# A change to a kernel

A Trainium2 kernel in raw Bass. Each change is traced through the code before it is run; then its result is given, and at the end why.

## The inputs

From the reference program:

~~~python
D_MODEL = 1024
BATCH = 1
SEQ = 512
DEPTH = 1
GRID_W = 64
CTX_LEN = 256
RET_HEADS = 4
RET_DK = 128
RET_DV = 128
RET_CHUNK = 128
WIN_HEADS = 8
WIN_KV_HEADS = 2
WIN_HEAD_DIM = 64
WINDOW = 128
WIN_BLOCK = 128
NA_HEADS = 8
NA_HEAD_DIM = 64
NA_ROWS_MAX = 8
NA_COLS = 16
N_EXPERTS = 16
EXPERT_HIDDEN = 1024
CAPACITY_FACTOR = 2
N_BRANCHES = 3
N_MOD = 6
ROPE_BASE = 10000.0
EPS = 1e-6
NEG_INF = -1e30
RET_QK = RET_HEADS * RET_DK
RET_V = RET_HEADS * RET_DV
WIN_Q = WIN_HEADS * WIN_HEAD_DIM
WIN_KV = WIN_KV_HEADS * WIN_HEAD_DIM
NA_W = NA_HEADS * NA_HEAD_DIM
IN_SPLITS = (('q_r', RET_QK), ('k_r', RET_QK), ('v_r', RET_V), ('g_r', RET_V),
             ('q_w', WIN_Q), ('k_w', WIN_KV), ('v_w', WIN_KV),
             ('q_n', NA_W), ('k_n', NA_W), ('v_n', NA_W),
             ('gates', N_BRANCHES * D_MODEL))
IN_COLS = 2 * RET_QK + 2 * RET_V + WIN_Q + 2 * WIN_KV + 3 * NA_W + N_BRANCHES * D_MODEL
KV_NAMES = ('k_r', 'v_r', 'k_w', 'v_w', 'k_n', 'v_n')
def setup_inputs(seed=0):
    out = dict(first_inputs(seed))
    for name, value in second_inputs(seed + 1).items():
        if name != "x":
            out[name + "_2"] = value
    return out
def setup_inputs(seed=0):
    import zlib
    import numpy as np
    out = dict(_drawn_inputs(seed))
    spreads = {}
    factors = {'b_mod': 2.985,
     'g_mix': 7.649,
     'g_ffn': 7.759,
     'ret_gn': 8.0,
     'win_sink': 8.0,
     'na_rpb': 8.0,
     'mla_q_norm_2': 8.0,
     'mla_kv_norm_2': 6.026,
     'gla_af_b_2': 5.416,
     'gla_ab_b_2': 5.725,
     'pool_scale_2': 4.481,
     'gla_af_w2_2': 3.973,
     'gla_ab_w2_2': 3.941,
     'gla_norm_2': 4.794}
    for name, (base, spread) in spreads.items():
        noise = np.random.default_rng([zlib.crc32(name.encode()), seed]).standard_normal(out[name].shape)
        drawn = base * np.exp(spread * noise) if base else spread * noise
        out[name] = jnp.asarray(drawn.astype(out[name].dtype))
    for name, factor in factors.items():
        out[name] = (out[name] * factor).astype(out[name].dtype)
    return out
~~~

## The kernel

This version passes the check below. Parts that the changes do not touch are left out, as marked.

~~~python
import concourse.bass as bass
from concourse import mybir
from contextlib import ExitStack
import numpy as np
P = 128
D = 1024
KT = D // P
CTX, SEQ = 256, 512
TOK = CTX + SEQ
TT = TOK // P
EPS = 1e-6
NE, CAP, FF = 16, 64, 1024
# ... lines 13 to 19 left out
ALL = ((0, 384), (384, 384))
# ... lines 21 to 24 left out
B2 = dict(q=0, kv=256, kr=384, mgate=416, px=928, pgate=1440, gq=1952, gk=2208, gv=2464, af=2976,
# ... lines 26 to 28 left out
OWN_CHUNKS = (range(TT), range(2, TT))
# ... lines 30 to 32 left out
def stream_plan():
    def cols(w, lead, name, c0, n):
        return [((name, t), w, lead, None, np.arange(c0 + t * P, c0 + t * P + P)) for t in range(n)]
    def rhs(w, lead, name, c0, n, per=2):
# ... lines 37 to 41 left out
    def mod2(l, b):
        return rhs("mod_w_2", (l,), (("mod2", l), b), b * D, D, per=1)
# ... lines 44 to 55 left out
    for f in range(0, KT, 2):
        for b, w, rows in ((0, "w_ret", None), (1, "w_win", win_rows), (2, "w_na", None)):
            for g in (f, f + 1):
                c0 = B1["gates"] + b * D + g * P
# ... lines 60 to 64 left out
        for kind in ("exp_gate", "exp_up", "exp_down"):
            both = [rhs("w_" + kind, (0, 2 * j + e), (kind, j, e), 0, FF, per=1) for e in (0, 1)]
            out += [tile for k in range(KT) for tile in (both[0][k], both[1][k])]
    for l in LAYERS:
        w = "w_in_2"
        out += cols(w, (l,), ("gq", l), B2["gq"], 2) + cols(w, (l,), ("gk", l), B2["gk"], 2)
        out += rhs(w, (l,), ("gv", l), B2["gv"], 512)
        small = np.full(P, -1)
        small[0:16] = B2["af"] + np.arange(16)
        small[32:48] = B2["ab"] + np.arange(16)
# ... lines 75 to 99 stand in the diff
def is_split(name):
# ... lines 101 to 103 left out
def is_modulation(name):
    kind = name[0] if isinstance(name[0], tuple) else (name[0],)
# ... lines 106 to 128 left out
def constants():
# ... lines 130 to 175 left out
        "t_count": np.broadcast_to(inv_count.reshape(1, -1), (P, 4 * TOK)).astype(f),
# ... lines 177 to 182 stand in the diff
    n = np.arange(P)
# ... lines 184 to 194 left out
def program(nc, dram, scratch, out):
# ... lines 196 to 212 left out
    with ExitStack() as ctx:
# ... lines 214 to 217 left out
        Hhi, Hlo = (ctx.enter_context(nc.sbuf_tensor(n, [P, KT * TOK], f32r))[:, :].rearrange("p (k t) -> p k t", k=KT)
# ... lines 219 to 228 left out
        with nc.sbuf_tensor("arena", [P, ARENA], f32) as arena:
# ... lines 230 to 234 left out
        def sem(name):
            if name not in sems:
                sems[name] = ctx.enter_context(nc.semaphore(name))
            return sems[name]
# ... lines 239 to 246 left out
        psum_full = sem("psum_full")
        group_no = {}
        def cols(*name):
            g = group_no[name]
            return psum[:, (g % 3) * 1024:(g % 3) * 1024 + 1024]
# ... lines 252 to 254 left out
        def Pm(name):
            a, b = PCOL[name]
            return par[:, a:b]
        def area(at, n):
            assert at + n <= ARENA, (at, n, ARENA)
            return arena[:, at:at + n]
        def split(ap, **kw):
            (k, v), = kw.items()
            return ap.rearrange(f"p ({k} n) -> p {k} n", **kw)
        def bank_view(ps, chunks):
            if chunks is ALL:
                return split(ps, a=2)[:, :, 0:384]
            return ps[:, 0:SEQ]
        def tok_view(ap, chunks):
            if chunks is ALL:
                return split(ap, a=2)
            return ap[:, CTX:TOK]
# ... lines 272 to 277 left out
        cond2 = split(small[:, 136:152], a=KT)
# ... lines 279 to 296 left out
        var = small[:, 436:460]
        rstd = small[:, 460:484]
# ... lines 299 to 305 left out
            def next(self, name, n=1):
                self.seen[name] = self.seen.get(name, 0) + n
                return sem(name), self.at(self.seen[name], name)
            def upto(self, name, total):
                self.seen[name] = max(total, self.seen.get(name, 0))
                return sem(name), self.at(total, name)
            def sig(self, name, n=1):
                self.made[name] = self.made.get(name, 0) + n
                self.last = (sem(name), self.made[name], name)
                return sem(name), n
            def read(self, *name):
                g = group_no[name]
                self.last = (psum_free[g % 3], g // 3 + 1, "slot")
                return psum_free[g % 3], 1
            def own(self):
                s, v, key = self.last
                return s, self.at(v, key)
            def written(self, *name):
                return psum_full, self.at(group_no[name] + 1, "groups")
            def taken(self, *name):
                g = group_no[name]
                return psum_free[g % 3], self.at(g // 3 + 1, "slot")
# ... lines 328 to 366 left out
        MRG = 9216
        mSG = split(area(MRG, 4 * TOK), a=4)
# ... lines 369 to 374 left out
        def branch_low(key, b, t, whole=arena_parts):
# ... lines 376 to 392 left out
        def gate_slot(f, b, g):
            return (3 * f + 2 * b + g - f) % 4
# ... lines 395 to 423 left out
        YG, YM, YP = (split(area(i * 3072, 3072), a=4) for i in range(3))
        G = 3072
# ... lines 426 to 432 left out
        gKT = area(G + 17152, 3072)
        def gChunk(i):
            at = G + 13056 + 4096 * i
            return (split(area(at, 512), a=4), split(area(at + 512, 512), a=4),
# ... lines 437 to 445 stand in the diff
        MW = M + 15360
        mCos, mSin = area(MW, 512), area(MW + 512, 512)
        mRaw = split(area(G + 21760, 2 * TOK), a=2)
# ... lines 449 to 461 stand in the diff
        pair_base = {n: sum(4 * len(ATT[m]) for m in PASSES[:i]) for i, n in enumerate(PASSES)}
# ... lines 463 to 476 left out
        def _(pe):
# ... lines 478 to 524 left out
            def project_tile(tile, name, chunks, first=False, src=(Hhi, Hlo), ready="hidden_ready"):
                hi, lo = weight_parts(*tile)
                ps = group(*name)
                for k in range(KT):
                    if first:
                        pe.wait_ge(*E.next(ready))
                    for n, (w, h) in enumerate(part_products(split(hi, a=KT), split(lo, a=KT), src)):
                        for ci, (c0, cn) in enumerate(chunks):
                            ins = mm(ps[:, ci * 512:ci * 512 + cn], w[:, k, :], h[:, k, c0:c0 + cn],
                                     k == 0 and n == 0, k == KT - 1 and n == 2)
                            if k == 0 and n == 0 and ci == 0:
                                refill(ins)
                ins.then_inc(psum_full, 1)
                split_reader.append((psum_full, state["g"]))
                done()
# ... lines 540 to 561 left out
            def modulation_sums(name, b, c):
                ps = group(name, "row", b)
                if state["owed"] and (name, b) != ("mod1", 1):
                    refill(mm(ps[0:2, 512:513], C("ident")[:, 0:2], C("ident")[:, 0:1], True, True))
                for k in range(KT):
                    w = weights((name, b), k)
                    for g in range(4):
                        ins = mm(ps[32 * g:32 * g + 2, 0:256], c[:, k, :], w[:, g * 256:(g + 1) * 256],
                                 k == 0, k == KT - 1)
                        if g == 0:
                            refill(ins)
                    done()
                ins.then_inc(psum_full, 1)
# ... lines 575 to 582 left out
            def token_sums(name, srcs, tiles):
                ps = group("stat", name)
                for i, src in enumerate(srcs):
                    for t in tiles:
                        at = i * TT + t
                        ins = mm(ps[:, at:at + 1], src[:, t * P:(t + 1) * P], C("ones")[:, 0:1], True, True)
                ins.then_inc(psum_full, 1)
            def spread(name, col, tiles):
                ps = group("rstd", name)
                for t in tiles:
                    ins = mm(ps[:, t * P:(t + 1) * P], rstd[:, col + t:col + t + 1].to_broadcast([P, P]),
                             C("ident"), True, True)
                ins.then_inc(psum_full, 1)
# ... lines 596 to 672 left out
            def merge(key, chunks, ys, tags, src0=0):
# ... lines 674 to 680 stand in the diff
                                project(("branch", key, b, g), w[:, :, i * P:(i + 1) * P], ys[b], 4, chunks,
                                        src0=src0)
                            done()
                            continue
# ... lines 685 to 985 left out
            for l in LAYERS:
# ... lines 987 to 996 left out
                for d in range(2):
                    for t in range(2):
                        ps = group("decay", l, d, t)
                        for ci, (c0, n) in enumerate(ALL):
                            ins = mm(ps[:, ci * 512:ci * 512 + n], w2[32 * d:32 * d + 16, t * P:(t + 1) * P],
# ... lines 1002 to 1013 stand in the diff
# ... lines 1014 to 1020 left out
# ... lines 1021 to 1026 stand in the diff
                    for cp in range(3):
# ... lines 1028 to 1039 left out
                for c in OWN_CHUNKS[l]:
# ... lines 1041 to 1043 left out
                    for d in range(2):
                        for t in range(2):
                            for s in range(4):
                                at = ((2 * d + t) * 4 + s) * 64
# ... lines 1048 to 1053 stand in the diff
                        hp = 64 * (h % 2)
                        terms = [(gV[:, c, h * P:(h + 1) * P], gAT[:, h * P:(h + 1) * P])]
                        for d in range(2):
                            if c != SCAN[d][0]:
                                terms.append((gS[hp:hp + 64, d, c, h // 2, :],
                                              QI[hp:hp + 64, 2 * d + h // 2, :]))
                        for n, (a, b) in enumerate(terms):
# ... lines 1061 to 1084 stand in the diff
                    done()
                w = weights("ukv", l)
                kv1 = mKV.rearrange("p (a n) -> p a n", a=1)
                for h in range(8):
                    project(("uk", l, h), w[:, h * 64:(h + 1) * 64].rearrange("p (a n) -> p a n", a=1),
                            kv1, 1, ALL, M=64)
# ... lines 1091 to 1112 left out
                mla_value = lambda t, hh, kt: mV[:, kt, (2 * t + hh) * 64:(2 * t + hh) * 64 + 64]
# ... lines 1114 to 1124 stand in the diff
                    ps = group("mixed", l, g)
                    for ci, (c0, n) in enumerate(own):
                        ins = mm(ps[:, ci * 512:ci * 512 + n], w[:, g, :], pO[:, g, c0:c0 + n], True, True)
# ... lines 1128 to 1136 left out
        def _(act):
# ... lines 1138 to 1151 left out
            def root(name, pick):
                act.wait_ge(*E.own())
                act_(tick[:, 7:8], C("eps"), ACT.Sqrt)
                act.wait_ge(*E.taken("stat", name))
                act_(pick(rstd), pick(var), ACT.Sqrt).then_inc(*E.sig("std_ready"))
            def pick_tokens(c0, n):
                return lambda a: a[:, c0:c0 + n]
            def pick_heads(t0, t1):
                return lambda a: split(a, h=4)[:, :, t0:t1]
            ahead_of = dict(owed=0, passed=0)
            def high():
                i = E.made.get("high_written", 0)
                if i in after_modulation[ahead_of["passed"]:]:
                    ahead_of["owed"] += 1
                    return
                n = split_tiles[i]
                act.wait_ge(*arrived(n))
                if i >= 2:
                    act.wait_ge(*split_reader[i - 2])
                act_(parts[:, i % 2, 0, :], tile_at(n), ACT.Copy).then_inc(*E.sig("high_written"))
            def high_again():
                ahead_of["passed"] += 1
                owed, ahead_of["owed"] = ahead_of["owed"], 0
                for _ in range(owed):
                    high()
            def modulation_rows(name, b):
                act.wait_ge(*E.written(name, "row", b))
                ps = cols(name, "row", b)
                for g in range(4):
                    ins = act_(modRow[name, b][0:2, g * 256:(g + 1) * 256], ps[32 * g:32 * g + 2, 0:256], ACT.Copy)
                ins.then_inc(*E.read(name, "row", b))
# ... lines 1183 to 1199 left out
            def evac(name, dst, chunks=None, n=None, func=ACT.Copy, rows=(0, P), ahead=False, **kw):
                if ahead:
                    high()
                act.wait_ge(*E.written(*name))
                ps = cols(*name)[rows[0]:rows[1], :]
                src = ps[:, 0:n] if chunks is None else bank_view(ps, chunks)
                act_(dst, src, func, **kw).then_inc(*E.read(*name))
            def attention(name, pw, y, col0, sink=False, before=None):
                pP, pT = pw
                us = units(ATT[name])
                nq, base = len(ATT[name]), pair_base[name]
                def exps(i):
                    t, hh, qi = us[i]
                    L, _ = spans(name, qi)
# ... lines 1214 to 1235 left out
                for i in range(len(us)):
# ... lines 1237 to 1240 left out
                    if i % 2:
# ... lines 1242 to 1244 left out
                        if base + i // 2 > 1:
                            act.wait_ge(*E.upto("outputs_done", base + i // 2 - 1))
                        act_(pT[:, i % 4, 0:n], ps[:, 0:n], ACT.Copy).then_inc(*E.read("T", name, i))
                collect(3)
            def gates(key, chunks):
                base = E.seen.get("merged_ready", 0)
                if key != 0:
                    act.wait_ge(*E.next("branches_ready", 4))
                for b in parted(key):
                    for t in range(4):
                        act_(branch_high(key, b, t), branch_whole(key, b, t), ACT.Copy)\
                            .then_inc(*E.sig("branch_high"))
# ... lines 1257 to 1262 stand in the diff
                            evac(("gate", key, b, g), tok_view(mSG[:, gate_slot(f, b, g), :], chunks),
                                 chunks, func=ACT.Sigmoid)
                        if b in parted(key):
                            high()
                act.wait_ge(*E.upto("merged_ready", base + KT))
# ... lines 1268 to 1271 left out
            act_(cond.rearrange("p a b -> p (a b)"), Pm("cond"), ACT.Silu).then_inc(*E.sig("cond_ready"))
            act_(cond2.rearrange("p a b -> p (a b)"), Pm("cond2"), ACT.Silu).then_inc(*E.sig("cond2_ready"))
            act_(lt1, Pm("decay"), ACT.Abs).then_inc(*E.sig("act_step"))
            act.wait_ge(*E.own())
            act_(lt2, lt1, ACT.Exp, scale=-1.0).then_inc(*E.sig("act_step"))
# ... lines 1277 to 1410 left out
            for l in LAYERS:
                own = ALL if l == 0 else IMG
                view = (lambda a: a) if l == 0 else img
# ... lines 1414 to 1429 left out
                for d in range(2):
                    for t in range(2):
# ... lines 1432 to 1434 left out
                        act_(tok_view(gT1[:, 2 * d + t, :], ALL), bank_view(ps, ALL), ACT.Abs, bias=bias)\
                            .then_inc(*E.sig("decay_abs"))
                flat = gT1.rearrange("p a n -> p (a n)")
                act.wait_ge(*E.next("decay_abs", 4))
# ... lines 1439 to 1462 stand in the diff
                    act_(QS, QS, ACT.Exp, scale=1.0 / 16)
                    ks = KS.rearrange("p d t s n -> p (d t s n)")
                    act_(ks, ks, ACT.Exp, scale=1.0 / 16)
                    act_(QI, gB[:, :, c * P:(c + 1) * P], ACT.Exp, scale=1.0 / 16)\
                        .then_inc(*E.sig("chunk_decays"))
                chunk_exps(OWN_CHUNKS[l][0])
# ... lines 1469 to 1504 stand in the diff
                attention(("mla", l), attn_area(MW), YM, CTX)
                if l == 0:
                    attention(("mlac", 0), attn_area(MW), YM, 0, before=("mla", 0))
                act.wait_ge(*E.own())
# ... lines 1509 to 1519 stand in the diff
                    if g >= 2:
                        act.wait_ge(*E.upto("pooled", base + g - 1))
                    high()
                    act.wait_ge(*E.written("px", l, g))
                    ps = cols("px", l, g)
                    x0 = (g % 2) * (TOK + 32)
                    if l == 0:
                        act_(pX[:, x0 + 8:x0 + 8 + CTX], ps[:, 0:CTX], ACT.Copy)
                        act_(pX[:, x0 + 280:x0 + 408], ps[:, CTX:384], ACT.Copy)
# ... lines 1529 to 1535 stand in the diff
                    evac(("out", ("l", l), f), tok_view(mOUT[:, f, :], own), own, ahead=f < KT - 2)
                    act.wait_ge(*E.taken("out", ("l", l), f))
                    square(mOUT, f, view)
                root(("post", l), pick_tokens(*((0, TT) if l == 0 else (2, 4))))
        @block.vector
        def _(dve):
            E = Eng(dve, "dve")
            V = nc.vector
            stt, tt_, ts_ = V.scalar_tensor_tensor, V.tensor_tensor, V.tensor_scalar
            def add_square(k, view=lambda a: a):
                dve.wait_ge(*E.next("squares_ready", 1 if k > 1 else 2))
                dve.wait_ge(*E.own())
                tt_(view(nRs), view(nRs), view(nSq[:, (k - 1) % 3, :]), ALU.add).then_inc(*E.sig("squares_added"))
# ... lines 1549 to 1551 left out
            def inverse(c0, n):
                dve.wait_ge(*E.next("std_ready"))
# ... lines 1554 to 1570 left out
            def scale_and_part(name, gain):
                dve.wait_ge(*E.written("rstd", name))
                ps = cols("rstd", name)
                def low(k):
                    dve.wait_ge(*E.next("hidden_high"))
                    tt_(Hlo[:, k, :], H3[:, k, :], Hhi[:, k, :], ALU.subtract).then_inc(*E.sig("hidden_ready"))
# ... lines 1577 to 1600 left out
            def attention(name, pw, y, col0, sink=False):
                pP, pT = pw
                us = units(ATT[name])
                nq, base = len(ATT[name]), pair_base[name]
                def maxes(i):
                    t, hh, qi = us[i]
                    L, _ = spans(name, qi)
# ... lines 1608 to 1623 left out
                def invert(t):
                    c0, n = (t % 2) * 8, 2 * nq
# ... lines 1626 to 1784 left out
            V.tensor_copy(wKb[64:128, :], wK[64:128, :]).then_inc(*E.sig("dve_step"))
# ... lines 1786 to 1850 left out
            V.tensor_tensor_scan(eC[0:NE, :], eA[0:NE, :], eM[0:NE, :], 0.0, ALU.mult, ALU.add).then_inc(*E.sig("dve_step"))
# ... lines 1852 to 1943 left out
            for l in LAYERS:
# ... lines 1945 to 1979 left out
                chunks = lambda a: a.rearrange("p a (c n) -> p (a c) n", n=P)
# ... lines 1981 to 2011 left out
                def chunk_exponents(c):
                    QI, QS, KS, _ = gChunk(c % 2)
# ... lines 2014 to 2044 left out
                for i in range(2):
                    V.memset(gChunk(i)[3].rearrange("p a s b n -> p (a s b n)"), 0.0).then_inc(*E.sig("dve_step"))
                dve.wait_ge(*E.taken("gq", l, 1))
                chunk_exponents(OWN_CHUNKS[l][0])
                for c in OWN_CHUNKS[l]:
# ... lines 2050 to 2062 left out
                                      .to_broadcast([P, 4, 2, 32]), ALU.mult)
# ... lines 2064 to 2086 stand in the diff
                dve.wait_ge(*E.next("pool_stage_done"))
                q0, qn = (0, TT) if l == 0 else (2, 4)
                dve.wait_ge(*E.written("stat", ("qn", l)))
                ps = cols("stat", ("qn", l))
                v = var[:, q0:q0 + qn]
                V.tensor_copy(v, ps[:, q0:q0 + qn]).then_inc(*E.sig("dve_step"))
                dve.wait_ge(*E.own())
                tt_(v, v, ps[:, TT + q0:TT + q0 + qn], ALU.add).then_inc(*E.read("stat", ("qn", l)))
                dve.wait_ge(*E.taken("stat", ("qn", l)))
                ts_(v, v, 1.0 / 256, EPS, ALU.mult, ALU.add).then_inc(*E.sig("rank_variances"))
                dve.wait_ge(*E.written("stat", ("kvn", l)))
                ps = cols("stat", ("kvn", l))
                ts_(var[:, TT:2 * TT], ps[:, 0:TT], 1.0 / 128, EPS, ALU.mult, ALU.add)\
                    .then_inc(*E.read("stat", ("kvn", l)))
                inverse(q0, TT + qn)
                dve.wait_ge(*E.written("rstd", ("qn", l)))
                ps = cols("rstd", ("qn", l))
                for t in range(2):
                    dve.wait_ge(*E.taken("mq", l, t))
                    x = view(mRaw[:, t, :])
# ... lines 2107 to 2117 stand in the diff
                    V.tensor_copy(tok_view(mK[0:64, h, :], ALL), bank_view(ps[0:64, :], ALL)).then_inc(*E.read("uk", l, h))
# ... lines 2119 to 2130 left out
                V.memset(tick[:, 1:2], 0.0).then_inc(*E.sig("dve_stage_done"))
# ... lines 2132 to 2142 stand in the diff
                    stt(y, bank_view(ps, own), Pm("pscale" + L)[:, g:g + 1], y, ALU.mult, ALU.mult).then_inc(*E.read("mixed", l, g))
                dve.wait_ge(*E.taken("mixed", l, 3))
                V.tensor_copy(tick[:, 5:6], YP[:, 3, TOK - 1:TOK]).then_inc(*E.sig("branches_ready", 4))
# ... lines 2146 to 2148 left out
                dve.wait_ge(*E.written("rstd", ("post", l)))
# ... lines 2150 to 2158 left out
        def _(pool):
# ... lines 2160 to 2165 left out
            def low(n=1):
                for _ in range(n):
                    i = E.made.get("tile_split", 0)
                    t = split_tiles[i]
                    pool.wait_ge(*E.next("high_written"))
                    G_.tensor_tensor(parts[:, i % 2, 1, :], tile_at(t), parts[:, i % 2, 0, :],
                                     ALU.subtract).then_inc(*E.sig("tile_split"))
# ... lines 2173 to 2197 left out
            pool.wait_ge(*E.written("gate", 0, 2, KT - 1))
            pool.dma_start(R3[:, :, CTX:TOK], dram["acts"][:, :, CTX:TOK]).then_inc(sem("residual_reloaded"), 16)
            pool.dma_start(R3[:, :, 0:CTX], dram["ctx2"]).then_inc(sem("ctx2_loaded"), 16)
# ... lines 2201 to 2205 left out
            pool.dma_start(eWR, dram["router"]).then_inc(sem("router_loaded"), 16)
            for l in LAYERS:
                if l == 0:
                    pool.wait_ge(*E.next("ctx2_loaded", 16))
                    pool.wait_ge(*E.next("residual_ready", 3 * KT))
# ... lines 2211 to 2223 stand in the diff
                pool.wait_ge(*E.next("dve_stage_done"))
                pool.dma_start(pCnt, dram["t_count"]).then_inc(sem("counts_loaded"), 16)
# ... lines 2226 to 2230 left out
                        ins = G_.memset(pX[:, b * (TOK + 32) + 8:b * (TOK + 32) + 264], 0.0)
# ... lines 2232 to 2241 stand in the diff
                    for n in range(g + 1):
                        o = pS[:, (n % 2) * w:(n % 2 + 1) * w]
# ... lines 2244 to 2246 left out
                        G_.tensor_tensor(o[:, new:w - new], a[:, new - s1:w - new - s1],
                                                a[:, new + s2:w - new + s2], ALU.add).then_inc(*E.sig("pool_step"))
# ... lines 2249 to 2256 left out
                    for x0, c0, n in segs:
# ... lines 2258 to 2264 stand in the diff
                pool.dma_start(R3, scratch).then_inc(sem("residual_reloaded"), 16)
                low(6)
                pool.wait_ge(sem("residual_reloaded"), 16 * (l + 2))
# ... lines 2268 to 2273 left out
        def _(sp):
            def load(u, s, used=None):
                if used is not None:
                    sp.wait_ge(sem("weights_used"), used)
                sp.dma_start(slot(s), dram["weights"][u, :, :]).then_inc(loaded[s], 16)
# ... lines 2279 to 2311 left out
    for i, (name, w, lead, rows, cols) in enumerate(plan):
# ... lines 2313 to 2350 left out
def kernel(**inputs):
# ... lines 2352 to 2365 left out
    nc = bacc.Bacc("TRN2", target_bir_lowering=False, num_devices=1)
# ... lines 2367 to 2372 stand in the diff
    got = run_bass_kernel_spmd(nc, [arrays], core_ids=[0]).results[0]["out_x"]
    return got.transpose(1, 0, 2).reshape(D, SEQ).T.reshape(1, SEQ, D)
~~~

## The check

Each version is built for the chip and then run in the instruction-level simulator with its race detector on. The run must end, and the outputs must be finite and agree with the reference within bounds. A version can fail by a data race, a semaphore race, a deadlock, NaN or inf, wrong values, a read of memory that it has not written, or a refusal by the build. The simulator fills memory that was never written with NaN and refuses most reads of bytes that still belong to an earlier tile.

## Change 1, to the kernel above

~~~diff
--- before.py
+++ after.py
@@ -75,25 +75,29 @@
         small[64:96] = B2["kr"] + np.arange(32)
         out.append((("small", l), w, (l,), None, small))
         out.append((("decay_w2", l), None, (l,), None, None))
+        fill = cols(w, (l,), ("mkv", l), B2["kv"], 1) + cols(w, (l,), ("ggate", l), B2["ggate"], 4)
+        fill += cols(w, (l,), ("mgate", l), B2["mgate"], 4)
+        for g in range(4):
+            fill += cols(w, (l,), ("pgate", l, g), B2["pgate"] + g * P, 1)
         mq = cols(w, (l,), ("mq", l), B2["q"], 2)
         if l == 0:
-            mq = mod2(1, 0) + mq[:1] + mod2(1, 1) + mq[1:] + mod2(1, 2)
-        out += mq + cols(w, (l,), ("ggate", l), B2["ggate"], 4)
-        out += cols(w, (l,), ("mkv", l), B2["kv"], 1)
+            out += mod2(1, 0) + fill[0:2] + mod2(1, 1) + fill[2:3] + mod2(1, 2) + fill[3:12]
+        else:
+            out += fill[0:12]
+        out += mq + fill[12:]
         for h in (0, 4):
             out.append((("uq", l, h), "mla_w_uq_2", (l,), None, np.arange(h * 96, h * 96 + 384)))
         ukv = np.arange(8)[:, None] * 128 + np.arange(64)[None, :]
         out.append((("ukv", l), "mla_w_ukv_2", (l,), None, np.r_[ukv.ravel(), ukv.ravel() + 64]))
-        out += cols(w, (l,), ("mgate", l), B2["mgate"], 4)
         for g in range(4):
             out += cols(w, (l,), ("px", l, g), B2["px"] + g * P, 1)
-            out += cols(w, (l,), ("pgate", l, g), B2["pgate"] + g * P, 1)
-        out.append((("pool_w", l), None, (l,), None, None))
         for f in range(0, KT, 2):
             for b, wb in ((0, "w_branch_mla_2"), (1, "w_branch_pool_2"), (2, "w_branch_gla_2")):
                 for g in (f, f + 1):
                     c0 = B2["merge"] + b * D + g * P
                     out.append((("gate", l, b, g), w, (l,), None, np.arange(c0, c0 + P)))
+                if (f, b) == (0, 0):
+                    out.append((("pool_w", l), None, (l,), None, None))
                 out.append((("branch", l, b, f), wb, (l,), None, np.arange(f * P, f * P + 2 * P)))
         out += cols("w_out_2", (l,), ("w_out", l), 0, KT)
     return out
@@ -177,6 +181,15 @@
     }
 GRID_ROWS, GRID_COLS = 8, 64
 IMG_CHUNKS = ((0, CTX), (CTX, SEQ))
+FILLERS = 13
+FILL_DECAYS = (6, 8)
+FILL_STATES = 2
+KEY_DECAYS_AT = (2, 6)
+def filler(l, i):
+    if i == 0:
+        return ("mkv", l), 0
+    kind, t = (("ggate", l), ("mgate", l))[(i - 1) // 4] if i < 9 else None, (i - 1) % 4
+    return (kind, t) if i < 9 else (("pgate", l, t), 0)
 COL_TILES = {5: np.r_[56:64, 0:8], 2: np.arange(8, 24), 3: np.arange(24, 40), 4: np.arange(40, 56)}
 COL_PAIRS = ((5, 2), (2, 3), (3, 4), (4, 5))
 def column_bias(rpb):
@@ -437,9 +450,8 @@
                     area(at + 1024, 2048).rearrange("p (d t s n) -> p d t s n", d=2, t=2, s=4),
                     area(at + 3072, 1024).rearrange("p (a s b n) -> p a s b n", a=4, s=4, b=2))
         gAT = area(G + 21248, 512)
-        gSq = split(area(G + 13056, 3072), a=4)
-        gRs = split(area(G + 17152, 3072), a=4)
-        SILU = split(area(G + 20224, 2 * TOK), a=2)
+        gSq = split(area(12288, 3072), a=4)
+        gGate = split(area(15360, 3072), a=4)
         M = 6144
         mQ, mK = split(area(M, 6144), a=8), split(area(M + 6144, 6144), a=8)
         mV = split(area(M + 12288, 3072), a=TT)
@@ -449,13 +461,14 @@
         mKV = area(MW + 1024 + 2 * TOK, TOK)
         mKR = area(3072, TOK)
         mTp = area(3072 + TOK, TOK)
-        mSil = split(area(23040, 2 * TOK), a=2)
+        mGate = split(area(21632, 3072), a=4)
+        lastFill = area(22528, TOK)
         mSq = split(area(9216, 3 * TOK), a=3)
-        PB = 9216
+        PB = 12288
         pX = area(PB, 2 * (TOK + 32))
-        pCnt = split(area(PB + 4096, 4 * TOK), a=4)
-        pS = area(PB + 8192, 2 * (TOK + 32))
-        pO = split(area(PB + 10240, 4 * TOK), a=4)
+        pCnt = split(area(PB + 1600, 4 * TOK), a=4)
+        pS = area(PB + 4672, 2 * (TOK + 32))
+        pO = split(area(PB + 6272, 4 * TOK), a=4)
         def units(qts):
             return [(t, hh, qi) for t in range(4) for qi in range(len(qts)) for hh in range(2)]
         ATT = {n: range(2) if n[0] == "mlac" else range(4) for n in PASSES}
@@ -674,7 +687,8 @@
                 for f in range(0, KT, 2):
                     for b in range(3):
                         for g in (f, f + 1):
-                            project_tile(("gate", *tags, b, g), ("gate", key, b, g), chunks)
+                            if key == 0 or (f, b) != (0, 0):
+                                project_tile(("gate", *tags, b, g), ("gate", key, b, g), chunks)
                         if b not in parted(key):
                             w = split(weights("branch", *tags, b, f), a=4)
                             for i, g in enumerate((f, f + 1)):
@@ -1002,12 +1016,15 @@
                                      gSM[32 * d:32 * d + 16, c0:c0 + n], True, True)
                         ins.then_inc(psum_full, 1)
                 done()
-                for t in range(2):
-                    if l == 0:
-                        modulation_sums(("mod2", 1), t, cond2)
+                def fill(i):
+                    name = filler(l, i)
+                    project_tile(name, ("fill", l, i), ALL if i == 0 else own)
+                def query(t):
                     project_tile((("mq", l), t), ("mq", l, t), own)
-                if l == 0:
-                    modulation_sums(("mod2", 1), 2, cond2)
+                for i in range(FILL_DECAYS[l]):
+                    if l == 0 and i in (0, 2, 3):
+                        modulation_sums(("mod2", 1), (0, 2, 3).index(i), cond2)
+                    fill(i)
                 pe.wait_ge(*E.next("decayed_keys", 2))
                 for d in range(2):
                     for cp in range(3):
@@ -1021,6 +1038,8 @@
                 if l == 0:
                     for b in range(3):
                         modulation_turn(("mod2", 1), b)
+                for i in range(FILL_DECAYS[l], FILL_DECAYS[l] + FILL_STATES):
+                    fill(i)
                 for p in range(TT // 2):
                     pe.wait_ge(*E.taken("gv", l, p))
                 for d in range(2):
@@ -1048,6 +1067,10 @@
                                 ins = mm(ps[:, at:at + 64], KS[:, d, t, s, :],
                                          QZ[:, 2 * d + t, s, :, :].rearrange("p b n -> p (b n)"), True, True)
                     ins.then_inc(psum_full, 1)
+                    if c < TT - 2:
+                        fill(FILLERS - 1 - (TT - 2) + c)
+                    else:
+                        query(c - (TT - 2))
                     pe.wait_ge(*E.next("chunk_weights"))
                     ps = group("Y", l, c)
                     for h in range(4):
@@ -1061,24 +1084,22 @@
                             at = (h % 2) * 512 + (h // 2) * P
                             ins = mm(ps[:, at:at + P], a, b, n == 0, n == len(terms) - 1)
                     ins.then_inc(psum_full, 1)
-                pe.wait_ge(*E.next("head_squares", 4))
-                token_sums(("gla", l), [gSq[:, h, :] for h in range(4)], OWN_CHUNKS[l])
-                project_tile((("ggate", l), 0), ("ggate", l, 0), own)
-                pe.wait_ge(*E.next("rstd_ready"))
-                for h in range(4):
-                    spread(("gla", l, h), h * TT, OWN_CHUNKS[l])
-                for t in range(1, 4):
-                    project_tile((("ggate", l), t), ("ggate", l, t), own)
-                project_tile((("mkv", l), 0), ("mkv", l), ALL)
                 pe.wait_ge(*E.next("head_squares", 2))
                 token_sums(("qn", l), [mSq[:, 0, :], mSq[:, 1, :]], OWN_CHUNKS[l])
                 pe.wait_ge(*E.next("head_squares"))
                 token_sums(("kvn", l), [mSq[:, 2, :]], range(TT))
+                fill(FILLERS - 1)
                 pe.wait_ge(*E.next("rstd_ready"))
                 spread(("qn", l), 0, OWN_CHUNKS[l])
                 spread(("kvn", l), TT, range(TT))
+                pe.wait_ge(*E.next("head_squares", 4))
+                token_sums(("gla", l), [gSq[:, h, :] for h in range(4)], OWN_CHUNKS[l])
                 pe.wait_ge(*E.next("rank_norms", 3))
                 for hb in (0, 4):
+                    if hb:
+                        pe.wait_ge(*E.next("rstd_ready"))
+                        for h in range(4):
+                            spread(("gla", l, h), h * TT, OWN_CHUNKS[l])
                     w = weights("uq", l, hb)[:, 0:768].rearrange("p (a n) -> p a n", a=2)
                     for h in range(hb, hb + 4):
                         project(("uq", l, h), w[:, :, (h - hb) * 96:(h - hb + 1) * 96], mRaw, 2, own, M=96)
@@ -1114,11 +1135,10 @@
                 attention(("mla", l), mla_score(CTX, True), mla_value, attn_area(MW))
                 if l == 0:
                     attention(("mlac", 0), mla_score(0, False), mla_value, attn_area(MW))
-                for t in range(4):
-                    project_tile((("mgate", l), t), ("mgate", l, t), own)
                 for g in range(4):
                     project_tile((("px", l, g), 0), ("px", l, g), own)
-                    project_tile((("pgate", l, g), 0), ("pgate", l, g), own)
+                for g in range(2):
+                    project_tile(("gate", l, 0, g), ("gate", ("l", l), 0, g), own)
                 w = split(weights("pool_w", l)[:, 0:512], a=4)
                 for g in range(4):
                     pe.wait_ge(*E.next("pooled"))
@@ -1257,6 +1277,8 @@
                 for f in range(0, KT, 2):
                     for b in range(3):
                         for g in (f, f + 1):
+                            if key != 0 and (f, b) == (0, 0):
+                                continue
                             high()
                             if (f, b) >= (0, 2):
                                 act.wait_ge(*E.taken("branch", key, *gate_before(f, b, g)))
@@ -1439,24 +1461,44 @@
                 act_(flat, flat, ACT.Exp, scale=-1.0).then_inc(*E.sig("act_step"))
                 act.wait_ge(*E.own())
                 act_(flat, flat, ACT.Ln, bias=1.0).then_inc(*E.sig("gla_ln"))
-                if l == 0:
-                    modulation_rows(("mod2", 1), 0)
-                    high_again()
+                def staged(s):
+                    return sem(f"spilled{s}"), 16 * E.made.get(f"spilled{s}", 0)
+                def fill(i):
+                    s = i % 2
+                    stage = mRaw[:, s, :] if i < FILLERS - 1 else lastFill
+                    cols_of = ALL if i == 0 else own
+                    if i < FILLERS - 1 and staged(s)[1]:
+                        act.wait_ge(*staged(s))
+                    evac(("fill", l, i), tok_view(stage, cols_of), cols_of, ahead=True)
+                    act.wait_ge(*E.own())
+                    c0 = 0 if cols_of is ALL else CTX
+                    act.dma_start(dram["spill"][i, :, c0:TOK], stage[:, c0:TOK]).then_inc(sem(f"spilled{s}"), 16)
+                    E.made[f"spilled{s}"] = E.made.get(f"spilled{s}", 0) + 1
+                def query(t):
+                    act.wait_ge(*staged(t))
+                    evac(("mq", l, t), tok_view(mRaw[:, t, :], own), own, ahead=True)
+                def decay_fill(i):
+                    if l == 0 and i in (0, 2, 3):
+                        modulation_rows(("mod2", 1), (0, 2, 3).index(i))
+                        high_again()
+                    fill(i)
+                decay_fill(0)
+                decay_fill(1)
                 act.wait_ge(*E.next("scans_ready"))
                 last = gB.rearrange("p a (c n) -> p (a c) n", n=P)[:, :, P - 1:P]
                 act_(expT.rearrange("p (a b) -> p a b", b=1), last, ACT.Exp, scale=1.0 / 16)\
                     .then_inc(*E.sig("chunk_decay_ready"))
-                for t in range(2):
-                    evac(("mq", l, t), tok_view(mRaw[:, t, :], own), own, ahead=True)
-                    if l == 0:
-                        modulation_rows(("mod2", 1), 1 + t)
-                        high_again()
-                act.wait_ge(*E.next("key_exponents"))
-                act_(flat, flat, ACT.Exp, scale=1.0 / 16).then_inc(*E.sig("key_decays"))
+                for i in range(2, FILL_DECAYS[l]):
+                    decay_fill(i)
+                    if i == KEY_DECAYS_AT[l]:
+                        act.wait_ge(*E.next("key_exponents"))
+                        act_(flat, flat, ACT.Exp, scale=1.0 / 16).then_inc(*E.sig("key_decays"))
                 for d in range(2):
                     for cp in range(3):
                         at = d * 1536 + cp * 512
                         evac(("KT", l, d, cp), gKT[:, at:at + 512], n=512)
+                for i in range(FILL_DECAYS[l], FILL_DECAYS[l] + FILL_STATES):
+                    fill(i)
                 def chunk_exps(c):
                     QI, QS, KS, _ = gChunk(c % 2)
                     act.wait_ge(*E.next("chunk_exponents"))
@@ -1469,36 +1511,40 @@
                 for c in OWN_CHUNKS[l]:
                     if c + 1 < TT:
                         chunk_exps(c + 1)
+                    if c < TT - 2:
+                        fill(FILLERS - 1 - (TT - 2) + c)
+                    else:
+                        query(c - (TT - 2))
                     act.wait_ge(*E.written("Y", l, c))
                     ps = cols("Y", l, c)
                     y = YG[:, :, c * P:(c + 1) * P].rearrange("p (t b) n -> p t b n", b=2)
                     src = split(ps, b=2)[:, :, 0:256].rearrange("p b (t n) -> p t b n", t=2)
                     act_(y, src, ACT.Copy).then_inc(*E.read("Y", l, c))
                 act.wait_ge(*E.taken("Y", l, TT - 1))
-                for h in range(4):
-                    act_(view(gSq[:, h, :]), view(YG[:, h, :]), ACT.Square).then_inc(*E.sig("head_squares"))
-                root(("gla", l), pick_heads(0 if l == 0 else 2, TT))
-                base = 8 * l
-                for t in range(4):
-                    if t >= 2:
-                        act.wait_ge(*E.upto("silu_used", base + t - 1))
-                    evac(("ggate", l, t), tok_view(SILU[:, t % 2, :], own), own, func=ACT.Silu, ahead=True)
-                act.wait_ge(*E.own())
                 act_(tick[:, 0:1], C("eps"), ACT.Copy).then_inc(*E.sig("act_stage_done"))
                 act.wait_ge(*E.next("dve_stage_done"))
                 act.wait_ge(*E.next("pool_stage_done"))
+                c0 = 0 if l == 0 else CTX
+                spilled = lambda i: dram["spill"][i:i + 4, :, c0:TOK].rearrange("a p n -> p a n")
+                act.dma_start(mKV, dram["spill"][0, :, :]).then_inc(sem("latent_reloaded"), 16)
+                act.dma_start(gGate[:, :, c0:TOK], spilled(1)).then_inc(sem("gates_reloaded"), 16)
                 act_(mKR[64:96, :], gSM[64:96, :], ACT.Copy).then_inc(*E.sig("rope_key_ready"))
                 act.wait_ge(*E.next("rope_key_ready"))
                 for t in range(2):
                     act_(view(mSq[:, t, :]), view(mRaw[:, t, :]), ACT.Square).then_inc(*E.sig("head_squares"))
-                act.wait_ge(*E.written("mkv", l))
-                ps = cols("mkv", l)
-                act_(tok_view(mSq[:, 2, :], ALL), bank_view(ps, ALL), ACT.Square)\
-                    .then_inc(*E.sig("head_squares"))
-                evac(("mkv", l), tok_view(mKV, ALL), ALL, ahead=True)
+                act.wait_ge(*E.next("latent_reloaded", 16))
+                act_(mSq[:, 2, :], mKV, ACT.Square).then_inc(*E.sig("head_squares"))
                 act.wait_ge(*E.next("rank_variances"))
                 root(("kvn", l), pick_tokens(0 if l == 0 else 2, 2 * TT if l == 0 else 2 * TT - 2))
+                for h in range(4):
+                    act_(view(gSq[:, h, :]), view(YG[:, h, :]), ACT.Square).then_inc(*E.sig("head_squares"))
+                fill(FILLERS - 1)
+                root(("gla", l), pick_heads(0 if l == 0 else 2, TT))
                 for h in range(8):
+                    if h == 4:
+                        act.wait_ge(*E.next("gates_reloaded", 16))
+                        for t in range(4):
+                            act_(view(gGate[:, t, :]), view(gGate[:, t, :]), ACT.Silu).then_inc(*E.sig("silu_ready"))
                     evac(("uq", l, h), tok_view(mQ[0:96, h, :], own), own, rows=(0, 96), scale=96 ** -0.5)
                 for t in range(TT):
                     evac(("uv", l, t), mV[:, t, :], n=512)
@@ -1509,11 +1555,10 @@
                 act_(tick[:, 0:1], C("eps"), ACT.Copy).then_inc(*E.sig("act_stage_done"))
                 act.wait_ge(*E.next("dve_stage_done"))
                 act.wait_ge(*E.next("pool_stage_done"))
-                base = 8 * l + 4
-                for t in range(4):
-                    if t >= 2:
-                        act.wait_ge(*E.upto("silu_used", base + t - 1))
-                    evac(("mgate", l, t), tok_view(mSil[:, t % 2, :], own), own, func=ACT.Silu, ahead=True)
+                for s in range(2):
+                    act.wait_ge(*staged(s))
+                act.dma_start(mGate[:, :, c0:TOK], spilled(5)).then_inc(sem("gates_reloaded"), 16)
+                act.dma_start(YP[:, :, c0:TOK], spilled(9)).then_inc(sem("pool_gates_reloaded"), 16)
                 act.wait_ge(*E.next("pads_zero"))
                 base = E.seen.get("pooled", 0)
                 for g in range(4):
@@ -1529,7 +1574,15 @@
                         act_(pX[:, x0 + 408:x0 + 792], ps[:, 512:896], ACT.Copy).then_inc(*E.read("px", l, g))
                     else:
                         act_(pX[:, x0 + 280:x0 + 792], ps[:, 0:SEQ], ACT.Copy).then_inc(*E.read("px", l, g))
-                    evac(("pgate", l, g), tok_view(YP[:, g, :], own), own, func=ACT.Silu, ahead=True)
+                    if g in (1, 2):
+                        act.wait_ge(*E.next(("gates_reloaded", "pool_gates_reloaded")[g - 1], 16))
+                        for t in range(4):
+                            y = view((mGate, YP)[g - 1][:, t, :])
+                            act_(y, y, ACT.Silu).then_inc(*E.sig("silu_ready"))
+                for g in range(2):
+                    high()
+                    evac(("gate", ("l", l), 0, g), tok_view(mSG[:, gate_slot(0, 0, g), :], own), own,
+                         func=ACT.Sigmoid)
                 act.wait_ge(*E.upto("pooled", base + 4))
                 gates(("l", l), own)
                 for f in range(KT):
@@ -2064,23 +2117,6 @@
                     ins.then_inc(*E.read("A", l, c))
                     dve.wait_ge(*E.taken("A", l, c))
                     tt_(gAT, gAT, back, ALU.add).then_inc(*E.sig("chunk_weights"))
-                own_cols = lambda a: split(a, h=4)[:, :, 0 if l == 0 else 2:TT]
-                dve.wait_ge(*E.written("stat", ("gla", l)))
-                ps = cols("stat", ("gla", l))
-                ts_(own_cols(var), own_cols(ps[:, 0:4 * TT]), 1.0 / P, EPS, ALU.mult, ALU.add)\
-                    .then_inc(*E.read("stat", ("gla", l)))
-                dve.wait_ge(*E.next("std_ready"))
-                V.reciprocal(own_cols(rstd), own_cols(rstd)).then_inc(*E.sig("rstd_ready"))
-                for h in range(4):
-                    dve.wait_ge(*E.written("rstd", ("gla", l, h)))
-                    y = view(YG[:, h, :])
-                    stt(y, y, Pm("glan" + L), view(cols("rstd", ("gla", l, h))[:, 0:TOK]), ALU.mult, ALU.mult)\
-                        .then_inc(*E.read("rstd", ("gla", l, h)))
-                dve.wait_ge(*E.taken("rstd", ("gla", l, 3)))
-                for t in range(4):
-                    dve.wait_ge(*E.taken("ggate", l, t))
-                    y = view(YG[:, t, :])
-                    tt_(y, y, view(SILU[:, t % 2, :]), ALU.mult).then_inc(*E.sig("silu_used"))
                 dve.wait_ge(*E.own())
                 V.memset(tick[:, 1:2], 0.0).then_inc(*E.sig("dve_stage_done"))
                 dve.wait_ge(*E.next("act_stage_done"))
@@ -2107,11 +2143,30 @@
                     stt(x, x, Pm("qnorm" + L)[:, t:t + 1], view(ps[:, 0:TOK]), ALU.mult, ALU.mult)\
                         .then_inc(*E.sig("rank_norms"))
                 spread_done(("qn", l))
-                dve.wait_ge(*E.taken("mkv", l))
+                dve.wait_ge(*E.next("latent_reloaded", 16))
                 dve.wait_ge(*E.written("rstd", ("kvn", l)))
                 stt(mKV, mKV, Pm("kvnorm" + L), cols("rstd", ("kvn", l))[:, 0:TOK], ALU.mult, ALU.mult)\
                     .then_inc(*E.sig("rank_norms"))
                 spread_done(("kvn", l))
+                own_cols = lambda a: split(a, h=4)[:, :, 0 if l == 0 else 2:TT]
+                dve.wait_ge(*E.written("stat", ("gla", l)))
+                ps = cols("stat", ("gla", l))
+                ts_(own_cols(var), own_cols(ps[:, 0:4 * TT]), 1.0 / P, EPS, ALU.mult, ALU.add)\
+                    .then_inc(*E.read("stat", ("gla", l)))
+                dve.wait_ge(*E.next("std_ready"))
+                V.reciprocal(own_cols(rstd), own_cols(rstd)).then_inc(*E.sig("rstd_ready"))
+                for h in range(4):
+                    dve.wait_ge(*E.written("rstd", ("gla", l, h)))
+                    y = view(YG[:, h, :])
+                    stt(y, y, Pm("glan" + L), view(cols("rstd", ("gla", l, h))[:, 0:TOK]), ALU.mult, ALU.mult)\
+                        .then_inc(*E.read("rstd", ("gla", l, h)))
+                dve.wait_ge(*E.taken("rstd", ("gla", l, 3)))
+                for t in range(4):
+                    dve.wait_ge(*E.next("silu_ready"))
+                    y = view(YG[:, t, :])
+                    ins = tt_(y, y, view(gGate[:, t, :]), ALU.mult)
+                ins.then_inc(*E.sig("dve_step"))
+                dve.wait_ge(*E.own())
                 for h in range(8):
                     dve.wait_ge(*E.written("uk", l, h))
                     ps = cols("uk", l, h)
@@ -2132,11 +2187,11 @@
                 dve.wait_ge(*E.next("act_stage_done"))
                 dve.wait_ge(*E.next("pool_stage_done"))
                 for t in range(4):
-                    dve.wait_ge(*E.taken("mgate", l, t))
+                    dve.wait_ge(*E.next("silu_ready"))
                     y = view(YM[:, t, :])
-                    tt_(y, y, view(mSil[:, t % 2, :]), ALU.mult).then_inc(*E.sig("silu_used"))
+                    tt_(y, y, view(mGate[:, t, :]), ALU.mult)
                 for g in range(4):
-                    dve.wait_ge(*E.taken("pgate", l, g))
+                    dve.wait_ge(*E.next("silu_ready"))
                     dve.wait_ge(*E.written("mixed", l, g))
                     ps = cols("mixed", l, g)
                     y = tok_view(YP[:, g, :], own)
@@ -2211,13 +2266,13 @@
                 else:
                     pool.wait_ge(*E.own())
                 pool.dma_start(scratch, R3).then_inc(sem("residual_saved"), 16)
-                low(17)
+                low(24)
                 pool.wait_ge(*E.own())
                 G_.memset(tick[:, 2:3], 0.0).then_inc(*E.sig("pool_stage_done"))
                 pool.wait_ge(*E.next("act_stage_done"))
                 pool.wait_ge(*E.next("dve_stage_done"))
                 pool.dma_start(area(MW, 1024), dram["t_mla"]).then_inc(sem("mla_tables_loaded"), 16)
-                low(1)
+                low(2)
                 pool.wait_ge(*E.own())
                 G_.memset(tick[:, 2:3], 0.0).then_inc(*E.sig("pool_stage_done"))
                 pool.wait_ge(*E.next("act_stage_done"))
@@ -2232,10 +2287,9 @@
                 ins.then_inc(*E.sig("pads_zero"))
                 pool.wait_ge(*E.next("pads_zero"))
                 pool.wait_ge(*E.next("counts_loaded", 16))
-                low(4)
                 for g in range(4):
+                    pool.wait_ge(*E.taken("px", l, g))
                     low()
-                    pool.wait_ge(*E.taken("px", l, g))
                     u = pX[:, (g % 2) * (TOK + 32):(g % 2 + 1) * (TOK + 32)]
                     a, w = u, TOK + 32
                     lo = 0
@@ -2258,7 +2312,6 @@
                         ins = G_.tensor_tensor(pO[:, g, c0:c0 + n], pO[:, g, c0:c0 + n], u[:, x0:x0 + n],
                                                ALU.subtract)
                     ins.then_inc(*E.sig("pooled"))
-                    low()
                 low(24 + 4 * len(parted(("l", l))))
                 pool.wait_ge(*E.written("gate", ("l", l), 2, KT - 1))
                 pool.wait_ge(*E.next("residual_saved", 16))
@@ -2367,6 +2420,7 @@
     f32 = mybir.dt.float32
     dram = {k[3:]: nc.dram_tensor(k, v.shape, f32, kind="ExternalInput").ap() for k, v in arrays.items()}
     out = nc.dram_tensor("out_x", (P, KT, SEQ), f32, kind="ExternalOutput").ap()
+    dram["spill"] = nc.dram_tensor("spilled_projections", (FILLERS, P, TOK), f32, kind="Internal").ap()
     dram["values"] = nc.dram_tensor("neighbourhood_values", (SEQ, 512), f32, kind="Internal").ap()
     scratch = nc.dram_tensor("saved_residual", (P, KT, TOK), f32, kind="Internal").ap()
     program(nc, dram, scratch, out)
~~~

### Trace

1. Hunks in order.
 - Stream plan: mkv, ggate, mgate and the first three pgate tiles move before mq. `pool_w` moves after the first two layer gates.
 - Constants: 13 fillers, with `filler` mapping 0 to mkv, 1-4 ggate, 5-8 mgate, 9-12 pgate.
 - Arena: `gSq` 12288, `gGate` 15360, `mGate` 21632, `lastFill` 22528, `PB` 12288.
 - `merge`/`gates`: skip (0,0) for layer keys.
 - PE: fills run during the decays, states and chunks. `token_sums`/`spread` for gla move later. Two gates run before the pool mix.
 - Act: fills are evacuated and DMAed to `dram["spill"]` on `spilled0/1`, then reloaded on `latent_reloaded`, `gates_reloaded`, `pool_gates_reloaded`.
 - DVE: gla norm moves after the rank norms and multiplies wait on `silu_ready`.
 - Pool: `low` counts become 24, 2 and 4 singles. An Internal DRAM tensor is added.

2. Does the filler order match the plan? `fill` holds mkv, ggate×4, mgate×4, pgate×4. Layer 0 places mod2 before fill 0, fill 2 and fill 3, and the code uses `i in (0, 2, 3)`. Fills 0-11 precede mq, and fill 12 follows it. Layer 0 runs 0-5, 6-7, then `8 + c` for c=0..3, which gives 8..11. Chunks 4 and 5 are queries 0 and 1. Layer 1 runs 0-7, 8-9, then c=2,3, which gives 10 and 11. The orders agree.

3. Does the staging of fills 0-11 race? `act.wait_ge(*staged(s))` precedes each reuse of `mRaw[:, s, :]`, so fill 2 waits for fill 0's DMA at 16 on `spilled0`. Both queries wait for `staged(t)`, so fills 10 and 11 have landed as well. Each semaphore has one DMA in flight, so the shared-semaphore hazard does not arise. The evacuation is followed by `act.wait_ge(*E.own())` before the DMA.

4. Are the reloads ordered behind the spills? Fill 0 of the spill goes to `mKV` and 1-4 go to `gGate`, both after the queries' waits. RAW through DRAM is closed by `staged(0)` and `staged(1)`. Spills 5-8 and 9-12 are reloaded after `for s in range(2): act.wait_ge(*staged(s))`, so fill 12 has landed too.

5. Do the split counts hold? Old lows up to the second barrier are 17+1=18. The new route has 13 fills + 2 queries = 15 tiles, where the old one had 2+4+1=7, so 8 more are needed: 26 = 24+2. Old total is 18+4+8=30 and the new total is 26+4=30. The two (0,0) gates keep their highs, now issued outside `gates`, and `low(24+...)` still covers them. Pool waits for `taken px g` before a `low`; the splits run ahead, so px 0 does not depend on that low. No cycle appears in the printed lines.

6. PSUM slots around the gla norm. With stat qn in slot a, stat kvn takes b, fill 12 c, spread qn a, spread kvn b and stat gla c, which needs fill 12 read. Act reads fill 12 after `root(("kvn"...))` and four squares, none of which needs gla sums. DVE reaches stat gla after the rank norms. `root(("gla"...))` overwrites `rstd` only after DVE took stat gla, and DVE gets there only after both rank spreads were written. No cycle and no overwrite there.

7. Pool areas: pX 12288-13888, pCnt 13888-16960, pS 16960-18560, pO 18560-21632, mGate 21632-24704. They are disjoint, and mSG 9216-12288 ends before pX. YP 6144-9216 is reloaded after the stage handshake, when mQ is dead. Those areas hold together.

8. `lastFill`: `area(22528, TOK)` is 22528-23296. MW is 6144+15360=21504, so mCos/mSin end at 22528 and mKV starts at 24064. At fill 12 the region is free: its former user gKT (20224-23296) is dead past the handshake.

9. When may 22528-23296 be overwritten? `fill(FILLERS - 1)` has s=0 and issues `act.dma_start(dram["spill"][12...], stage...)`, incrementing `spilled0`. The next Act lines are root, the uq and uv evacuations with only `gates_reloaded` between, and then `attention(("mla", l), attn_area(MW), YM, CTX)`. The next `staged(0)` wait stands after the attention and the next handshake. `gates_reloaded` belongs to an earlier DMA. The Trainium skill's DMA page says that DMAs are not ordered by issue and that only the completion semaphore shows the transfer done. No other engine waits on `spilled0` in a printed line.

10. Does attention write there? The body of `attn_area` is left out. Its base is MW=21504. The page shows `pT[:, i % 4, 0:n]`, four slots. MLA keys span CTX plus SEQ, as V has TT=6 key tiles, so n is plausibly 768 and pT 3072 words, with pP slots besides. The base argument and the room up to mRaw's end at 26368 (4864 words) leave no likely placement that avoids 22528-23296. Attention's writes to pP/pT then have nothing ordering them after the DMA's read.

11. A second suspicion: `gGate` 15360-18432 is loaded by DMA before `act_(mKR[64:96, :], gSM[64:96, :], ...)`. Where gSM lies is left out. G+12288=15360 to gChunk(0) at 16128 is exactly 768 words, a fitting slot for a [P, TOK] tensor. If it is there, that reload races with the copy as well. This remains unproved.

12. The remaining new operands are legal: SBUF-to-DRAM DMAs issued from Act, partition first on the SBUF side, and activations in place on SBUF. The silu counts match: four in gla, four for mGate and four for YP, each waited for once.

13. Ranking: the unwaited read of `lastFill` under the attention buffers comes on every schedule as an unordered pair. The possible gSM overwrite is met earlier but is of the same class. Counts, order and slots look sound, so the forecast is a data race reported by the detector.

Verdict before the run: it fails with a data race (chance of passing: 22 in 100).

### Result

The version failed with a data race.

~~~text
RaceCondition: Single-core race (core 0)
WRITE(arena) without proper synchronization with prior op READ(arena) that updates spilled0 to 112, but this WRITE only waited on spilled0 >= 96. The prior op is SDMA packets on HWDGE queue of Activation (qActDynamicHW) engines 0,1,2,3,4,5,6,7,8,9,10,11,12,13,14,15 (#31 on engine 0).
Prior Instruction I-14482 : ACT DMACopy wait:S[psum_free2]>=139 out=[dt.float32@spilled_projections_set+1179648:[[768, 128], [1, 768]]] in=[dt.float32@arena_set+22528:[[26507, 128], [1, 768]]] queue=qActDynamicHW mode=Copy oob_is_err=True cce_op=AluOpType.bypass single_packet=False ant_dge_precooked=True  update:S[spilled0]+=16
Current Instruction I-14525 : ACT Activation wait:S[psum_full]>=457 out=[dt.float32@arena_set+22272:[[26507, 128], [1, 768]], dt.float32@small_set+249:[[520, 128], [1, 1]]] in=[dt.float32@psum_set:[[4096, 128], [1, 768]], dt.float32@small_set+233:[[520, 128], [1, 1]], 1, 0] func=ActivationFunctionType.Exp  update:S[psum_free0]++1
~~~

## Trying a fix

Steps 9 and 10 found this fault. The read is fill 12's DMA from arena column 22528, raising spilled0 to 112, seven fills of 16. The Exp I-14525 writes 22272 to 23040, knowing only 96, fill 10's count. Act needs `staged(0)` before its attention; that keeps fill 12 early.

~~~diff
--- before.py
+++ after.py
@@ -1549,4 +1549,5 @@
                 for t in range(TT):
                     evac(("uv", l, t), mV[:, t, :], n=512)
+                act.wait_ge(*staged(0))
                 attention(("mla", l), attn_area(MW), YM, CTX)
                 if l == 0:
~~~

The wait asks for spilled0 at 112 in layer 0, and for the matching later total in layer 1, so all 16 increments of fill 12 come before any Exp on its stage. The DMA was issued earlier on Act and depends on nothing after it, so no deadlock arises, and no count changes. The remaining risk is a fault hidden after attention, in the moved pool areas, the reloaded gates or layer 1's early writes to `mRaw`. Chance of passing: 76 in 100.

The patched version passed the check.

The run confirms that the added wait closes the reported pair and that no further fault shows in the simulator; the patched version was not run on a chip. The patch cures the fault. It gives up the overlap of filler 12's DMA with the start of attention. The later pair of `staged(s)` waits now adds nothing, so moving it ahead of attention would serve as well.

## Why change 1 failed

The deciding rule comes from the DMA page of the Trainium skill: only the full completion increment shows a DMA done, and Act's issue order does not hold a later activation behind it. Before the change filler 12's projection was not spilled, so this DMA did not exist.

A chip has the same hazard: a late DMA would store softmax numbers as pool gate tile 3. The `uq` and `uv` evacuations give it time, so corruption may be rare.

The trace in hindsight. The forecast was right, and by the real cause. Step 9 decided it.

Step 10 rested on the left-out body of `attn_area` and guessed the overlap; the message confirms it with an Exp output. Step 8 named only gKT as the former user of the region; `KS` of `gChunk(1)`, at 21248 to 23296, covers it too and was used later, and it is also dead past the handshake. Step 11 guessed where gSM lies. The patched version keeps that reload and copy in the same order and passes with the race detector on, so the check finds no race there. It also agrees with steps 2 to 7 under the same check.

To carry over. When a DMA issued from Act reads from SBUF, find the next compute instruction that writes those words, even under another buffer's name, and check that a wait that shows that DMA complete, such as one for its full semaphore increment, is ordered before it. A wait placed before the reload orders the reload and what follows it, but not a writer of the staging area that comes earlier.
